# A change to a kernel

A Trainium2 kernel in Tile. Each change is traced through the code before it is run; then its result is given, and at the end why.

## The inputs

From the reference program:

~~~python
D_MODEL = 1024
BATCH = 1
SEQ = 2048
DEPTH = 2
CHUNK = 64
MIX_WIDTH = D_MODEL
ATT_HEADS = 8
ATT_HEAD_DIM = 64
ATT_WIDTH = ATT_HEADS * ATT_HEAD_DIM
LEFT_CHUNKS = 8
BAND = (LEFT_CHUNKS + 1) * CHUNK
REL_CLIP = 256
RET_HEADS = 4
RET_HEAD_DIM = 128
RET_WIDTH = RET_HEADS * RET_HEAD_DIM
SPLIT_WIDTHS = (ATT_WIDTH, ATT_WIDTH, ATT_WIDTH, ATT_WIDTH,
                RET_WIDTH, RET_WIDTH, RET_WIDTH, RET_WIDTH)
IN_WIDTH = sum(SPLIT_WIDTHS)
EPS = 1e-6
ROPE_BASE = 10000.0
NEG_INF = -1e30
kernel_name = "hybrid_chunked_attn_retention"
_drawn_inputs = setup_inputs
def setup_inputs(seed: int = 0) -> dict:
    key = jax.random.key(seed)
    kx, kg, ki, ko, kb, kf = jax.random.split(key, 6)
    x = jax.random.normal(kx, (BATCH, SEQ, D_MODEL), jnp.float32)
    positions = jnp.arange(SEQ, dtype=jnp.int32)
    norm_gain = 1.0 + 0.02 * jax.random.normal(kg, (DEPTH, D_MODEL), jnp.float32)
    w_in = jax.random.normal(ki, (DEPTH, D_MODEL, IN_WIDTH), jnp.float32) * D_MODEL ** -0.5
    w_out = jax.random.normal(ko, (DEPTH, MIX_WIDTH, D_MODEL), jnp.float32) * MIX_WIDTH ** -0.5
    rel_bias = 0.1 * jax.random.normal(kb, (DEPTH, ATT_HEADS, 2 * REL_CLIP + 1), jnp.float32)
    final_gain = 1.0 + 0.02 * jax.random.normal(kf, (D_MODEL,), jnp.float32)
    return {"x": x, "positions": positions, "norm_gain": norm_gain, "w_in": w_in,
            "w_out": w_out, "rel_bias": rel_bias, "final_gain": final_gain}
def setup_inputs(seed=0):
    import zlib
    import numpy as np
    out = dict(_drawn_inputs(seed))
    spreads = {}
    factors = {'rel_bias': 8.0, 'final_gain': 2.703}
    for name, (base, spread) in spreads.items():
        noise = np.random.default_rng([zlib.crc32(name.encode()), seed]).standard_normal(out[name].shape)
        drawn = base * np.exp(spread * noise) if base else spread * noise
        out[name] = __import__('jax').numpy.asarray(drawn.astype(out[name].dtype))
    for name, factor in factors.items():
        out[name] = (out[name] * factor).astype(out[name].dtype)
    return out
~~~

## The kernel

This version passes the check below. Parts that the changes do not touch are left out, as marked.

~~~python
from contextlib import ExitStack
import concourse.bass as bass
import concourse.tile as tile
from concourse import mybir
from concourse.masks import make_identity
from concourse._compat import with_exitstack
F16 = mybir.dt.float16
BF16 = mybir.dt.bfloat16
F32 = mybir.dt.float32
I32 = mybir.dt.int32
AF = mybir.ActivationFunctionType
ALU = mybir.AluOpType
AX = mybir.AxisListType
PSUM = bass.MemoryType.PSUM
DRAM = bass.MemoryType.DRAM
P = 128
EPS = 1e-6
HALF_PI = 1.5707963267948966
RELW = 767
NEG = -1e20
LN_PSC = 10 * 0.6931471805599453
@with_exitstack
def hybrid_trunk(ctx: ExitStack, tc: tile.TileContext, x, pos, gain, gcol, w_in, w_out, rel, fgain,
                 invf, dmask, dcol, out):
    nc = tc.nc
    SEQ, D = x.shape
    DEPTH = w_in.shape[0]
    KT = D // P
    NT = SEQ // P
    NS = SEQ // 512
    NSW = 4
    act, dve, pool, pe, sp = nc.scalar, nc.vector, nc.gpsimd, nc.tensor, nc.sync
    E = mybir.EngineType
    ctx.enter_context(tc.manual_schedule(engines={E.PE, E.Activation, E.DVE, E.Pool}))
    cp = ctx.enter_context(tc.tile_pool(name="cp", bufs=1))
    b1 = ctx.enter_context(tc.tile_pool(name="b1", bufs=1))
    b2 = ctx.enter_context(tc.tile_pool(name="b2", bufs=2))
    b3 = ctx.enter_context(tc.tile_pool(name="b3", bufs=3))
    hp = ctx.enter_context(tc.tile_pool(name="hp", bufs=NS))
    w4 = ctx.enter_context(tc.tile_pool(name="w4", bufs=3))
    gp = ctx.enter_context(tc.tile_pool(name="gp", bufs=5))
    dp = ctx.enter_context(tc.tile_pool(name="dp", bufs=1, space=DRAM))
    psD = ctx.enter_context(tc.tile_pool(name="psD", bufs=2, space=PSUM))
    psS = ctx.enter_context(tc.tile_pool(name="psS", bufs=1, space=PSUM))
    psR = ctx.enter_context(tc.tile_pool(name="psR", bufs=4, space=PSUM))
    quarter = cp.tile([P, 1], F32, tag="warm", name="quarter")
    pool.memset(quarter, HALF_PI)
    rdc = cp.tile([P, 4], F32, tag="rdc", name="rdc")
    act.activation(rdc[:, 0:1], quarter, AF.Sin)
    ones = cp.tile([P, 1], BF16, tag="ones", name="ones")
    pool.memset(ones, 1.0)
    ident = cp.tile([P, P], F32, tag="ident", name="ident")
    make_identity(nc, ident)
    mhalf = cp.tile([P, 1], F32, tag="mhalf", name="mhalf")
    pool.memset(mhalf, -0.5)
    invf_sb = cp.tile([P, 1], F32, tag="invf", name="invf_sb")
    gsb = cp.tile([P, DEPTH * KT], F32, tag="gsb", name="gsb")
    dcs = cp.tile([P, 12], F32, tag="dcs", name="dcs")
    y_d = [dp.tile([P, D], F32, tag=f"y_d{t}", name=f"y_d{t}") for t in range(NT)]
    x_d = [dp.tile([P, D], F32, tag=f"x_d{t}", name=f"x_d{t}") for t in range(NT)]
    tab_d = [dp.tile([2, P, 512], F32, tag=f"tab{n}", name=f"tab{n}") for n in range(NS)]
    TWO_PI = 6.283185307179586
    P1 = TWO_PI * 4096.0
    PA, PB, PC, PD = 25600.0, 134.0, 1.921875, 84.0 / 16384.0
    PE_ = P1 - PA - PB - PC - PD
    QA = 6.28125
    QB = round((TWO_PI - QA) * 2.0 ** 21) / 2.0 ** 21
    QC = TWO_PI - QA - QB
    MAGIC = 12582912.0
    PI_CL = 3.14159250259399414
# ... lines 71 to 77 left out
        def mulsub(dst, kk, c):
            dve.scalar_tensor_tensor(out=dst, in0=kk, scalar=-c, in1=dst, op0=ALU.mult, op1=ALU.add)
        def rnd(dst, src, mul):
            dve.tensor_scalar(dst, src, mul, MAGIC, op0=ALU.mult, op1=ALU.add)
            dve.tensor_scalar(dst, dst, -MAGIC, None, op0=ALU.add)
# ... lines 83 to 114 left out
    TAB_STEPS = 18
    class St:
        pass
    def norm_scale(sq, nm, ig=None, k=14):
        e = b2.tile([P, 1], I32, tag="p2e", name=f"e{nm}")
        s = b2.tile([P, 1], I32, tag="p2s", name=f"s{nm}", bufs=8)
        i = b2.tile([P, 1], I32, tag="p2i", name=f"i{nm}", bufs=12)
        dve.tensor_scalar(e, sq.bitcast(I32), 24, 23, op0=ALU.logical_shift_right, op1=ALU.logical_shift_left)
        dve.tensor_scalar(s, e, -1.0, float((190 + k) << 23), op0=ALU.mult, op1=ALU.add)
        dve.tensor_scalar(i, e, float((64 - k) << 23), None, op0=ALU.add)
        if ig is not None:
            dve.tensor_tensor(i.bitcast(F32), i.bitcast(F32), ig, op=ALU.mult)
        return s.bitcast(F32), i.bitcast(F32)
    gains = {}
    def gain_load(l):
        g = gains.setdefault(l, St())
        g.b = cp.tile([P, D], F32, tag="gb", name=f"gb{l}")
        sp.dma_start(g.b, gain[l:l + 1, :].to_broadcast([P, D]))
    def gain_scale(l):
        g = gains.setdefault(l, St())
        small = lambda tag, w=1, t=F32: b2.tile([P, w], t, tag=tag, name=f"{tag}{l}", bufs=1)
        m, gk = small("gsq", KT), small("gsk", KT)
# ... lines 137 to 142 left out
        g.i = b2.tile([P, 1], F32, tag="gi", name=f"gi{l}")
# ... lines 144 to 155 left out
        g.m = b2.tile([P, 1], F32, tag="gm", name=f"gm{l}")
        g.e = b2.tile([P, 1], F32, tag="ge", name=f"ge{l}")
        g.s = b2.tile([P, 1], I32, tag="gv", name=f"gv{l}", bufs=1)
# ... lines 159 to 164 left out
    def mul_cols(tag, a, b, c, nm, bufs=3):
        t_ = b2.tile([P, 1], F32, tag=tag, name=f"{tag}{nm}", bufs=bufs)
        act.activation(t_, a, AF.Copy, scale=c)
        if b is not None:
            act.activation(t_, t_, AF.Copy, scale=b[:, 0:1])
        return t_
    hT = {}
    ring = {}
    def squares(xt, nm, junk):
        ss = b2.tile([P, 1], F32, tag="ss", name=f"ss{nm}", bufs=4)
        act.activation(junk, xt, AF.Square, accum_out=ss)
        return ss
    def rms_of(ss, m, e, nm):
        dve.tensor_scalar(ss, ss, m, e, op0=ALU.mult, op1=ALU.add)
        rs = b2.tile([P, 1], F32, tag="rs", name=f"rs{nm}", bufs=4)
        pool.tensor_tensor(rs, ss, mhalf, op=ALU.pow)
        return rs
    def hT_of(l, n):
        if (l, n) not in hT:
            hT[l, n] = (hp.tile([P, KT, 512], F16, tag="hTh", name=f"hTh{l}_{n}"),
                        hp.tile([P, KT, 512], F16, tag="hTl", name=f"hTl{l}_{n}"))
        return hT[l, n]
    def row_pair(nm):
        return (b2.tile([P, 1280], F16, tag="sc", name=f"rh{nm}")[:, 0:D],
                b2.tile([P, 1280], F16, tag="pq", name=f"rl{nm}")[:, 0:D])
    def rows_hi(rows, xt, s_=None):
        act.activation(rows[0], xt, AF.Copy, scale=1.0 if s_ is None else s_[:, 0:1])
    def rows_lo(rows, xt, s_=None):
        if s_ is None:
            dve.tensor_tensor(rows[1], xt, rows[0], op=ALU.subtract)
        else:
            dve.scalar_tensor_tensor(out=rows[1], in0=xt, scalar=s_[:, 0:1], in1=rows[0], op0=ALU.mult, op1=ALU.subtract)
    def transpose_rows(rows, dh, dl):
        sp.dma_start_transpose(out=dh, in_=rows[0])
        sp.dma_start_transpose(out=dl, in_=rows[1])
    class Tok:
        def __init__(self, t, xt, rows):
            self.t, self.x, self.rows, self.nm = t, xt, rows, f"n0_{t}"
            self.hh, self.hl = (h_[:, :, t % 4 * P:(t % 4 + 1) * P] for h_ in hT_of(0, t // 4))
        def sq(self):
            self.ss = b2.tile([P, 1], F32, tag="ss", name=f"ss{self.nm}", bufs=4)
            act.activation(self.hh, self.x.rearrange("p (k c) -> p k c", c=P), AF.Square, accum_out=self.ss)
        def rs(self):
            m, e = (gains[0].m, gains[0].e) if self.rows else (2.0 ** -20 / D, 2.0 ** -20 * EPS)
            self.r = rms_of(self.ss, m, e, self.nm)
        def mul(self):
            dve.scalar_tensor_tensor(out=self.x, in0=self.x, scalar=self.r[:, 0:1], in1=gains[0].b, op0=ALU.mult,
                                     op1=ALU.mult)
        def tr(self):
            self.pt = []
            for h in range(2):
                pt = psR.tile([P, KT // 2, P], F32, tag="small", name=f"pt{self.nm}_{h}")
                for kt in range(KT // 2):
                    c = (h * KT // 2 + kt) * P
                    pe.transpose(pt[:, kt, :], self.x[:, c:c + P], ident)
                self.pt.append(pt)
        def hi(self):
            if self.rows:
                self.rw = (self.rows[:, 0:D], self.rows[:, D:2 * D])
                act.activation(self.rw[0], self.x, AF.Copy)
                return
            for h in range(2):
                act.activation(self.hh[:, h * KT // 2:(h + 1) * KT // 2, :], self.pt[h], AF.Copy,
                               scale=gains[0].s[:, 0:1])
        def lo(self):
            if self.rows:
                dve.tensor_tensor(self.rw[1], self.x, self.rw[0], op=ALU.subtract)
                return
            for h in range(2):
                ks = slice(h * KT // 2, (h + 1) * KT // 2)
                dve.scalar_tensor_tensor(out=self.hl[:, ks, :], in0=self.pt[h], scalar=gains[0].s[:, 0:1],
                                         in1=self.hh[:, ks, :], op0=ALU.mult, op1=ALU.subtract)
        def dma(self):
            transpose_rows(self.rw, self.hh, self.hl)
    TSEC = (0, 1, 4, 5)
    VSEC = (2, 6, 3, 7)
    def load_sec(src, nm, halves=False):
        v = src.rearrange("(k p) c -> p k c", p=P)
        if not halves:
            st = w4.tile([P, KT, P], F32, tag="w4", name=f"st{nm}")
            sp.dma_start(st, v)
            return [(st, 0, KT)]
        h = KT // 2
        st = [b2.tile([P, 3 - i, 512], F16, tag=("rot2", "rot3")[i], name=f"st{nm}_{i}") for i in range(2)]
        st = [t_[:, 0:2].rearrange("p a c -> p (a c)").bitcast(F32).rearrange("p (k c) -> p k c", c=P) for t_ in st]
        for i in range(2):
            sp.dma_start(st[i], v[:, i * h:(i + 1) * h, :])
        return [(st[i], i * h, (i + 1) * h) for i in range(2)]
    keep = lambda i: i
    def sumsq(sts, nm, dst):
        m1 = b2.tile([P, len(sts)], F32, tag="m1", name=f"m1{nm}", bufs=4)
        for i, (st, k0, k1) in enumerate(sts):
            act.activation(st if dst is None else dst[:, k0:k1, :], st, AF.Square, accum_out=m1[:, i:i + 1])
        if len(sts) == 2:
            dve.tensor_tensor(m1[:, 0:1], m1[:, 0:1], m1[:, 1:2], op=ALU.add)
        return m1[:, 0:1]
    def lowp(m1, nm):
        mb = b2.tile([P, 1], BF16, tag="mb", name=f"mb{nm}", bufs=4)
        dve.tensor_copy(mb, m1)
        return mb
    def allsum(mb, nm, lo=2.0 ** -60, ps=None):
        if ps is None:
            ps = psR.tile([P, 512], F32, tag="small", name=f"ms{nm}")
        pe.matmul(ps[:, 0:1], ones.to_broadcast([P, P]), mb, start=True, stop=True)
        m2 = b2.tile([P, 1], F32, tag="m2", name=f"m2{nm}")
        dve.tensor_scalar(m2, ps[:, 0:1], lo, None, op0=ALU.max)
        return m2
    def convert(sts, dh, dl, s_):
        for (st, k0, k1) in sts:
            act.activation(dh[:, k0:k1, :], st, AF.Copy, scale=s_[:, 0:1])
        yield
        for (st, k0, k1) in sts:
            dve.scalar_tensor_tensor(out=dl[:, k0:k1, :], in0=st, scalar=s_[:, 0:1], in1=dh[:, k0:k1, :],
                                     op0=ALU.mult, op1=ALU.subtract)
        yield
# ... lines 280 to 282 left out
    def T_units(g, iv, nm, j):
        if j == 1:
            g.c = mul_cols("c", iv[0], iv[1], 2.0 ** 9, nm)
            g.nc = mul_cols("nc", g.c, None, -1.0, nm)
            g.ci = b2.tile([P, 1], F32, tag="ci", name=f"ci{nm}", bufs=3)
            dve.reciprocal(g.ci, g.c)
        if j == 3:
            g.qk = mul_cols("qk", iv[2], iv[3], 1.0, nm)
            dve.tensor_scalar(g.msk, g.msk, g.rd, 2.0 ** (-7 - g.s), op0=ALU.mult, op1=ALU.mult)
    class Sections:
        def __init__(self, l, s, g, halves=False):
            g.msk = b2.tile([P, P], F32, tag="msk", name=f"msk{l}_{s}")
            sp.dma_start(g.msk, dmask[:, s, :])
            g.rd, g.s = rdc[:, s:s + 1], s
            self.l, self.s, self.g, self.halves = l, s, g, halves
            self.nm = f"T{l}_{s}"
            self.sts, self.sq, self.iv, self.sv = [], [None] * 4, [None] * 4, [None] * 4
            g.h = b3.tile([P, 4, KT, P], F16, tag="wh", name=f"wh{self.nm}")
            g.l = b3.tile([P, 4, KT, P], F16, tag="wl", name=f"wl{self.nm}")
        def load(self, j):
            o = TSEC[j] * 512 + self.s * P
            self.sts.append(load_sec(w_in[self.l, :, o:o + P], f"{self.nm}{j}", self.halves))
        def square(self, j):
            nm = f"{self.nm}{j}"
            self.sq[j] = lowp(sumsq(self.sts[j], nm, self.g.h[:, j]), nm)
        def scale(self, j):
            nm = f"{self.nm}{j}"
            self.sv[j], self.iv[j] = norm_scale(allsum(self.sq[j], nm), nm, gains[self.l].i)
        def split(self, j):
            g, iv, nm = self.g, self.iv, self.nm
            yield from convert(self.sts[j], g.h[:, j], g.l[:, j], self.sv[j])
            g.tdone = j + 1
            T_units(g, iv, nm, j)
    def prep_T(l, s, g, halves=False, w=None):
        w = w or Sections(l, s, g, halves)
        w.load(0)
        yield
        for j in range(4):
            if j < 3:
                w.load(j + 1)
            yield
            w.square(j)
            yield
            yield
            yield
            w.scale(j)
            yield from w.split(j)
# ... lines 330 to 344 left out
    def prep_V(l, s, g):
        nm = f"V{l}_{s}"
        g.vh = b3.tile([P, KT, 512], F16, tag="wh", name=f"wh{nm}")
        g.vl = b3.tile([P, KT, 512], F16, tag="wl", name=f"wl{nm}")
        c0 = s * P
        sts = []
        def ld(j):
            o = VSEC[j] * 512 + c0
            sts.append(load_sec(w_in[l, :, o:o + P], f"{nm}{j}"))
        def sq(j):
            return sumsq(sts[j], f"{nm}{j}", g.vh[:, :, j * P:(j + 1) * P])
        def cv(j, s_):
            return convert(sts[j], g.vh[:, :, j * P:(j + 1) * P], g.vl[:, :, j * P:(j + 1) * P], s_)
        def rest(k):
            for _ in range(k):
                yield
        ld(0)
        ld(1)
        yield
        iv = [None] * 3
        m1 = [None] * 2
        for j in range(2):
            yield
            m1[j] = lowp(sq(j), f"{nm}{j}")
            yield from rest(3)
            m = allsum(m1[j], f"{nm}{j}")
            sv, iv[j] = norm_scale(m, f"{nm}{j}", gains[l].i)
            yield from cv(j, sv)
            ld(2 + j)
        yield from rest(1)
        m2 = sq(2)
        yield
        yield from rest(1)
        m3 = sq(3)
        dve.tensor_tensor(m2, m2, m3, op=ALU.add)
        m2 = lowp(m2, f"{nm}2")
        yield
        yield from rest(2)
        m = allsum(m2, f"{nm}2")
        sv, iv[2] = norm_scale(m, f"{nm}2", gains[l].i)
        for _ in V_units(l, s, g, iv, nm):
            pass
        yield from cv(2, sv)
        yield from cv(3, sv)
        g.vdone = 4
    def prep_V_next(l, g):
        nm = f"V{l}_0"
# ... lines 392 to 394 left out
        for j in (2, 3):
            st = b2.tile([P, KT, P], F32, tag="q", name=f"st{nm}{j}")
# ... lines 397 to 399 left out
        g.vh = b3.tile([P, KT, 512], F16, tag="wh", name=f"wh{nm}")
        g.vl = b3.tile([P, KT, 512], F16, tag="wl", name=f"wl{nm}")
# ... lines 402 to 410 left out
        for j in (2, 0, 1):
            sv, iv[j] = norm_scale(allsum(m[j], f"{nm}{j}"), f"{nm}{j}", gains[l].i)
            for i in ((2, 3) if j == 2 else (j,)):
                yield from convert(sts[i], hi[i], lo[i], sv)
        yield from V_units(l, 0, g, iv, nm)
        g.vdone = 4
    def prep_Omax(l, go):
        nm = f"O{l}"
        mm = b2.tile([P, 1], F32, tag="omax", name=f"omax{nm}")
        st = load_sec(w_out[l, :, 0:P], f"{nm}m0")
# ... lines 421 to 434 left out
        go.os = b2.tile([P, 1], F32, tag="o_s", name=f"o_s{l}")
        go.oi = b2.tile([P, 1], F32, tag="o_i", name=f"o_i{l}")
# ... lines 437 to 439 left out
    def prep_O(l, c, g, go):
        nm = f"O{l}_{c}"
        g.vh = b3.tile([P, KT, 512], F16, tag="wh", name=f"wh{nm}")
        g.vl = b3.tile([P, KT, 512], F16, tag="wl", name=f"wl{nm}")
        sts = [load_sec(w_out[l, :, c * 512:c * 512 + P], f"{nm}0")]
        yield
        for j in range(4):
            if j < 3:
                o = c * 512 + (j + 1) * P
                sts.append(load_sec(w_out[l, :, o:o + P], f"{nm}{j + 1}"))
            yield from convert(sts[j], g.vh[:, :, j * P:(j + 1) * P], g.vl[:, :, j * P:(j + 1) * P], go.os)
    toep = {}
    NH = 4 * 2 * DEPTH
    rel_d = dp.tile([NH, RELW + 1], F32, tag="rel_d", name="rel_d")
    def rel_reverse():
        c8 = (RELW + 1) // P
        rl = b2.tile([P, D], F32, tag="q", name="rl")
        rt = b1.tile([P, c8, NH], F32, tag="dT", name="rt")
        anti = b1.tile([P, KT, P], F16, tag="ktok", name="anti").rearrange("p k c -> p (k c)").bitcast(F32)[:, 0:P]
# ... lines 459 to 464 left out
        ps = psR.tile([P, c8, NH], F32, tag="small", name="rlt")
# ... lines 466 to 469 left out
        for hf in range(2):
            pr = psR.tile([P, c8 // 2, P], F32, tag="small", name=f"rlr{hf}")
# ... lines 472 to 477 left out
    def bias_scratch(l, s):
        for hh in range(2):
            h = 2 * s + hh
            d = dp.tile([P * RELW], F32, tag=f"toep{h % 4}", name=f"toep{l}_{h}")
            i = sp.dma_start(d.rearrange("(p w) -> p w", w=RELW),
                             rel_d[l * 8 + h:l * 8 + h + 1, 1:RELW + 1].to_broadcast([P, RELW]))
            if (l, s) != (0, 0):
                tc.keep_in_program_order(i)
            toep[l, h] = d
        yield
    def bias_tiles(l, s, g):
        g.bias = []
        for hh in range(2):
            h = 2 * s + hh
            bt = b3.tile([P, 640], F32, tag="bias", name=f"bias{l}_{h}")
# ... lines 493 to 502 left out
    def in_turn(i):
        if not ring.get("free"):
            return
        tc.keep_in_program_order(i)
    def flow(k=0):
        if len(pipe) > k:
            pipe.pop(0)()
    deferred = []
    def later(k, fn):
        deferred.append([k, fn])
    def tick():
        due = []
        for d in deferred:
            d[0] -= 1
            if d[0] <= 0:
                due.append(d)
        for d in due:
            deferred.remove(d)
            d[1]()
    def in_order(apart, terms):
        return [(kt, w) for w in terms for kt in range(KT)] if apart else [(kt, w) for kt in range(KT) for w in terms]
    def dense_T(l, s, n, g, st):
        hh, hl = hT[l, n]
        nm = f"{l}_{s}_{n}"
        st.tabc = b1.tile([P, 512], F32, tag="tabc", name=f"tabc{nm}")
        st.tabs = b1.tile([P, 512], F32, tag="tabs", name=f"tabs{nm}")
        def tab_load():
            while n not in tab_done:
                pull(1)
            in_turn(sp.dma_start(st.tabc, tab_d[n][0]))
            in_turn(sp.dma_start(st.tabs, tab_d[n][1]))
        first = (l, s, n) == (0, 0, 0)
        def soon(fn):
            if first:
                fn()
            else:
                later(1, fn)
        def evacuate(j, ps):
            if j == 0:
                st.q = b2.tile([P, 2, 2, 512], F16, tag="q", name=f"q{nm}")
                qq = b1.tile([P, 2, 512], F16, tag="qq", name=f"qq{nm}")
                act.activation(qq[:, 0, :], ps, AF.Copy, scale=2.0 ** -16)
                def q_rest():
                    dve.scalar_tensor_tensor(out=qq[:, 1, :], in0=ps, scalar=2.0 ** -16, in1=qq[:, 0, :], op0=ALU.mult,
                                             op1=ALU.subtract)
                    soon(q_copies)
                def q_copies():
                    for hx in range(2):
                        for half in range(2):
                            in_turn(sp.dma_start(st.q[half * 64:half * 64 + 64, hx], qq[hx * 64:hx * 64 + 64]))
                soon(q_rest)
            elif j == 1:
                st.k = b3.tile([P, 2, 512], F16, tag="k", name=f"k{nm}")
                kk = b1.tile([P, 2, 512], F16, tag="swp", name=f"kk{nm}")
                kh, kl = kk[:, 0, :], kk[:, 1, :]
                act.activation(kh, ps, AF.Copy, scale=2.0 ** -16)
                def k_rest():
                    dve.scalar_tensor_tensor(out=kl, in0=ps, scalar=2.0 ** -16, in1=kh, op0=ALU.mult, op1=ALU.subtract)
                    sp.dma_start(st.k[0:64, 0, :], kh[0:64, :])
                    sp.dma_start(st.k[64:128, 1, :], kh[64:128, :])
                    sp.dma_start(st.k[64:128, 0, :], kl[0:64, :])
                    sp.dma_start(st.k[0:64, 1, :], kl[64:128, :])
                soon(k_rest)
            else:
                w = 5 - j
                rot = b2.tile([P, w, 512], F16, tag=f"rot{j}", name=f"rot{nm}_{j}")
                if j == 2:
                    raw = rot[:, 1:3].rearrange("p a c -> p (a c)").bitcast(F32)
                else:
                    raw = b1.tile([P, 512], F32, tag="qq", name=f"raw{nm}")
                act.activation(raw, ps, AF.Copy, scale=2.0 ** -16)
                def swap(rot=rot, raw=raw, j=j):
                    swp = b1.tile([P, 512], F32, tag="swp", name=f"swp{nm}_{j}")
                    sp.dma_start(swp[0:64, :], raw[64:128, :])
                    sp.dma_start(swp[64:128, :], raw[0:64, :])
                    def turn():
                        pool.tensor_tensor(raw, raw, st.tabc, op=ALU.mult)
                        pool.tensor_tensor(swp, swp, st.tabs, op=ALU.mult)
                        pool.tensor_tensor(raw, raw, swp, op=ALU.add)
                    def upper():
                        act.activation(rot[:, 0], raw, AF.Copy)
                    def lower():
                        dve.tensor_tensor(rot[:, 1], raw, rot[:, 0], op=ALU.subtract)
                    def third():
                        act.activation(rot[:, 2], rot[:, 0], AF.Copy, scale=2.0 ** -11)
                    def tokens():
                        st.kt = b1.tile([P, KT, P], F16, tag="ktok", name=f"kt{nm}")
                        sp.dma_start_transpose(out=st.kt, in_=rot.rearrange("p a c -> p (a c)"))
# ... lines 591 to 606 left out
        if first:
            ps = [psD.tile([P, 512], F32, tag="dense", name=f"dT{nm}_{j}") for j in range(2)]
# ... lines 609 to 619 left out
        for j in range(2 if first else 0, 4):
            if j == 2 and not first:
                tab_load()
            if first:
                ps = psR.tile([P, 512], F32, tag="small", name=f"dT{nm}_{j}")
            else:
                ps = psD.tile([P, 512], F32, tag="dense", name=f"dT{nm}_{j}")
# ... lines 627 to 629 left out
            for kt, (w_, h_) in in_order(j == 0, ((g.h, hh), (g.l, hh), (g.h, hl))):
                pe.matmul(ps, w_[:, j, kt, :], h_[:, kt, :], start=(m == 0), stop=(m == 23))
                m += 1
                if m in (8, 16) or (m == 24 and first):
                    yield
            evacuate(j, ps)
            yield
    def dense_V(l, s, n, g, st):
        hh, hl = hT[l, n]
        nm = f"{l}_{s}_{n}"
        st.v = b3.tile([P, 4, 2, 129], F16, tag="v", name=f"v{nm}")
        pool.memset(st.v[:, :, :, 64:65], 1.0)
        st.rv, st.g = [], []
        while g.vdone < 4:
            pull(1)
        for a in range(4):
            ps = psD.tile([P, 512], F32, tag="dense", name=f"dV{nm}_{a}")
            m = 0
            for kt, (w_, h_) in in_order(a == 0, ((g.vh, hh), (g.vh, hl), (g.vl, hh))):
                pe.matmul(ps, h_[:, kt, a * P:(a + 1) * P], w_[:, kt, :], start=(m == 0), stop=(m == 23))
                m += 1
                if m in (8, 16):
                    yield
            rv = gp.tile([P, 3, P], F16, tag="rv", name=f"rv{nm}_{a}")
            gt = gp.tile([P, 256], F32, tag="gt", name=f"gt{nm}_{a}")
            pv_ = ps[:, 0:P].rearrange("p (h d) -> p h d", h=2)
            vh_ = st.v[:, a, :, 0:64]
            act.activation(vh_, pv_, AF.Copy, scale=2.0 ** -16)
            act.activation(gt, ps[:, 256:512], AF.Tanh, scale=g.ugh[:, 0:1])
            act.activation(rv[:, 0], ps[:, P:256], AF.Copy, scale=g.urv[:, 0:1])
            act.activation(rv[:, 2], rv[:, 0], AF.Copy, scale=2.0 ** -11)
            def rests(a=a, ps=ps, pv_=pv_, vh_=vh_, rv=rv, gt=gt):
                dve.scalar_tensor_tensor(out=st.v[:, a, :, 65:129], in0=pv_, scalar=2.0 ** -16, in1=vh_,
                                         op0=ALU.mult, op1=ALU.subtract)
                dve.scalar_tensor_tensor(out=rv[:, 1], in0=ps[:, P:256], scalar=g.urv[:, 0:1], in1=rv[:, 0],
                                         op0=ALU.mult, op1=ALU.subtract)
                dve.scalar_tensor_tensor(out=gt, in0=gt, scalar=1.0, in1=ps[:, 256:512], op0=ALU.add, op1=ALU.mult)
            later(1, rests)
            st.rv.append(rv)
            st.g.append(gt)
            yield
    def attention(l, s, n, g, st, prev):
# ... lines 672 to 676 left out
        def qk(a, hx):
# ... lines 678 to 683 left out
            S = psS.tile([P, 1024], F32, tag="S", name=f"S{u.nm}")
            cs = slice(a * P, (a + 1) * P)
            cuts = sorted({0, nb} | {j for j in range(nb) if u.kts[j] == (st, 0) or j == 4})
            for j0, j1 in zip(cuts, cuts[1:]):
                q_, a_ = u.kts[j0]
# ... lines 689 to 692 left out
            v = b2.tile([P, 640], F32, tag="sc", name=f"sc{u.nm}")[:, 0:w]
            m = b2.tile([P, 1], F32, tag="mq", name=f"mq{u.nm}")
# ... lines 695 to 698 left out
            pq = b2.tile([P, 1280], F16, tag="pq", name=f"pq{u.nm}")
            act.activation(pq[:, 0:w], v, AF.Copy)
            pool.tensor_tensor(pq[:, w:2 * w], v, pq[:, 0:w], op=ALU.subtract)
            u.p = b2.tile([P, 10, P], F16, tag="pT", name=f"pT{u.nm}")[:, 0:2 * nb, :]
            later(1, lambda: sp.dma_start_transpose(out=u.p, in_=pq[:, 0:2 * w]))
            return u
        def pv(u):
            t = 4 * n + u.a
            o = psR.tile([P, 512], F32, tag="small", name=f"o{u.nm}")
# ... lines 708 to 712 left out
            def out_():
                rl = b2.tile([P, 1], F32, tag="rl", name=f"rl{u.nm}")
                dve.reciprocal(rl, o[:, 64:65])
                dve.tensor_tensor(rl, rl, g.ka, op=ALU.mult)
                if u.hx == 0:
                    ya[u.a] = b2.tile([P, P], F32, tag="ya", name=f"ya{u.nm}")
                y = ya[u.a]
                vs = slice(u.hx * 64, u.hx * 64 + 64)
                dve.scalar_tensor_tensor(out=y[:, vs], in0=o[:, 0:64], scalar=rl[:, 0:1], in1=st.g[u.a][:, vs],
                                         op0=ALU.mult, op1=ALU.mult)
                if u.hx == 1:
                    later(1, lambda: in_turn(sp.dma_start(y_d[t][:, s * P:(s + 1) * P], y)))
# ... lines 725 to 736 left out
    def products(out_, pairs):
        for i, (w_, m_) in enumerate(pairs):
            pe.matmul(out_, w_, m_, start=(i == 0), stop=(i + 1 == len(pairs)))
    def upper_of(dst, src):
        act.activation(dst[:, 0], src, AF.Copy, scale=2.0 ** -11)
    def rest_of(dst, src):
        dve.scalar_tensor_tensor(out=dst[:, 1], in0=dst[:, 0], scalar=-2.0 ** 11, in1=src, op0=ALU.mult, op1=ALU.add)
    def retention(l, s, n, g, st):
        for a in range(4):
# ... lines 746 to 749 left out
            r1 = psR.tile([P, 512], F32, tag="small", name=f"r1{nm}")
            products(r1[:, 0:P], [(st.rk[:, i, cs], st.rq[:, j, cs]) for i, j in ((0, 0), (0, 1), (1, 0))])
            dT = b1.tile([P, 2, P], F16, tag="dT", name=f"dT{nm}")
            later(1, lambda r1=r1: dve.tensor_tensor(r1[:, P:2 * P], r1[:, 0:P], g.msk, op=ALU.mult))
            later(2, lambda dT=dT, r1=r1: upper_of(dT, r1[:, P:2 * P]))
            later(3, lambda dT=dT, r1=r1: rest_of(dT, r1[:, P:2 * P]))
            yield
            r2 = psR.tile([P, 512], F32, tag="small", name=f"r2{nm}")
            rv = st.rv[a]
            terms = [(dT[:, 0], rv[:, 0]), (dT[:, 0], rv[:, 1])]
            if t > 0:
                sh = ring["halves"]
                terms += [(st.rq[:, 0, cs], sh[:, 0]), (st.rq[:, 1, cs], sh[:, 0]), (st.rq[:, 2, cs], sh[:, 1])]
            products(r2[:, 0:P], terms + [(dT[:, 1], rv[:, 2])])
            if not last:
                kh, kl = st.kt[:, a, :], st.kt[:, 4 + a, :]
                products(r2[:, P:2 * P], [(kh, rv[:, 0]), (kh, rv[:, 1]), (kl, rv[:, 0])])
                if t == 0:
                    ring["state"] = b1.tile([P, P], F32, tag="state", name=f"state{nm}")
                ns = ring["state"]
                sh = ring["halves"] = b1.tile([P, 2, P], F16, tag="sh", name=f"sh{nm}")
                def add(r2=r2, ns=ns, t=t):
                    if t > 0:
                        dve.scalar_tensor_tensor(out=ns, in0=r2[:, P:2 * P], scalar=2.0 ** (-7 - s), in1=ns,
                                                 op0=ALU.mult, op1=ALU.add)
                    else:
                        dve.tensor_scalar(ns, r2[:, P:2 * P], 2.0 ** (-7 - s), None, op0=ALU.mult)
# ... lines 777 to 780 left out
            ss = b2.tile([P, 1], F32, tag="rss", name=f"rss{nm}")
            def root(ss=ss):
                dve.tensor_scalar(ss, ss, g.ra[:, 0:1], g.re[:, 0:1], op0=ALU.mult, op1=ALU.add)
                pool.tensor_tensor(ss, ss, mhalf, op=ALU.pow)
            def fin(t=t, a=a, r2=r2, ss=ss, nm=nm):
                y = b1.tile([P, P], F32, tag="yr", name=f"yr{nm}")
                dve.scalar_tensor_tensor(out=y, in0=r2[:, 0:P], scalar=ss[:, 0:1], in1=st.g[a][:, P:256],
                                         op0=ALU.mult, op1=ALU.mult)
                later(1, lambda: in_turn(sp.dma_start(y_d[t][:, 512 + s * P:512 + (s + 1) * P], y)))
# ... lines 790 to 794 left out
    def y_load(l, t):
        u = St()
        u.nm = f"y{l}_{t}"
        u.t = t
        if t < 8:
            u.y = w4.tile([P, D], F32, tag="w4", name=f"yy{u.nm}")
        else:
            u.y = b2.tile([P, D], F32, tag="q", name=f"yy{u.nm}")
        sp.dma_start(u.y, y_d[t])
        return u
    def x_load(l, u):
        if l + 1 == DEPTH or u.t < 12:
            f = (hT[l, 0] if l + 1 == DEPTH else hT_of(l + 1, NS - 1))[u.t // 2 % 2].rearrange("p k c -> p (k c)").bitcast(F32)
            u.x = f[:, u.t % 2 * D:(u.t % 2 + 1) * D]
        else:
            u.x = w4.tile([P, D], F32, tag="w4", name=f"xx{u.nm}")
        sp.dma_start(u.x, x[u.t * P:(u.t + 1) * P, :] if l == 0 else x_d[u.t])
    def y_squares(l, u):
        u.m = b2.tile([P, 1], F32, tag="ym", name=f"ym{u.nm}")
        if l + 1 == DEPTH or u.t < 8:
            f = (hT[l, 1] if l + 1 == DEPTH else hT_of(l + 1, NS - 2))[u.t // 2 % 2].rearrange("p k c -> p (k c)")
            u.rows = [f[:, (u.t % 2 * 2 + i) * D:(u.t % 2 * 2 + i + 1) * D] for i in range(2)]
        else:
            u.rows = row_pair(u.nm)
        act.activation(u.rows[0], u.y, AF.Square, accum_out=u.m)
    def y_scale(u, go):
        dve.tensor_scalar(u.m, u.m, 2.0 ** -100, None, op0=ALU.max)
        u.sy, iy = norm_scale(u.m, u.nm)
        u.sc = b2.tile([P, 1], F32, tag="osc", name=f"osc{u.nm}", bufs=4)
        dve.tensor_tensor(u.sc, iy, go.oi, op=ALU.mult)
    def y_turn(u):
        if u.t + 1 == NT:
            u.h, u.lo = (b2.tile([P, 10, P], F16, tag="pT", name=f"y{c}{u.nm}")[:, 0:KT, :] for c in "hl")
        else:
            u.h = b1.tile([P, KT, P], F16, tag=("tabc", "qq")[u.t % 2], name=f"yh{u.nm}")
            u.lo = b1.tile([P, KT, P], F16, tag=("tabs", "swp")[u.t % 2], name=f"yl{u.nm}")
        transpose_rows(u.rows, u.h, u.lo)
    def final(t, xt, at):
        def sq():
            return squares(xt, f"f{t}", psS.tile([P, D], F32, tag="S", name=f"fj{t}"))
        def mul(rs):
            keep(dve.scalar_tensor_tensor(out=xt, in0=xt, scalar=rs[:, 0:1], in1=ring["fg"], op0=ALU.mult, op1=ALU.mult))
            sp.dma_start(out[t * P:(t + 1) * P, :], xt)
        r = []
        at(2, lambda: r.append(sq()))
        at(3, lambda: r.append(rms_of(r[0], 1.0 / D, EPS, f"f{t}")))
        at(5, lambda: mul(r[1]))
    def residual(l, t, xt, at, rows, on_pe):
        hh, hl = (h_[:, :, t % 4 * P:(t % 4 + 1) * P] for h_ in hT_of(l, t // 4))
        nm = f"n{l}_{t}"
        u = St()
        def sq():
            u.ss = squares(xt.rearrange("p (k c) -> p k c", c=P), nm, hh)
        def root():
            u.rs = rms_of(u.ss, gains[l].m, gains[l].e, nm)
        def mul():
            u.x = xt if on_pe or rows else psS.tile([P, D], F32, tag="S", name=f"xn{nm}")
            dve.scalar_tensor_tensor(out=u.x, in0=xt, scalar=u.rs[:, 0:1], in1=gains[l].b, op0=ALU.mult, op1=ALU.mult)
        def turn():
            u.p = psS.tile([P, KT, P], F32, tag="S", name=f"pt{nm}")
            for kt in range(KT):
                pe.transpose(u.p[:, kt, :], xt[:, kt * P:(kt + 1) * P], ident)
        def upper():
            if on_pe:
                act.activation(hh, u.p, AF.Copy)
            else:
                u.rows = rows or row_pair(nm)
                rows_hi(u.rows, u.x)
        def lower():
            if on_pe:
                dve.tensor_tensor(hl, u.p, hh, op=ALU.subtract)
            else:
                rows_lo(u.rows, u.x)
        at(2, sq)
        at(3, root)
# ... lines 870 to 879 left out
    def final_half(t, xt, c):
        lo, hi = xt[:, 0:512], xt[:, 512:1024]
        junk = psS.tile([P, D], F32, tag="S", name=f"fj{t}_{c}")
        ss = b2.tile([P, 1], F32, tag="ss", name=f"ssf{t}_{c}", bufs=4)
# ... lines 884 to 890 left out
        rs = b2.tile([P, 1], F32, tag="rs", name=f"rsf{t}", bufs=4)
        pool.tensor_tensor(rs, ss, mhalf, op=ALU.pow)
        dve.scalar_tensor_tensor(out=hi, in0=hi, scalar=rs[:, 0:1], in1=ring["fg"][:, 512:1024], op0=ALU.mult,
                                 op1=ALU.mult)
        act.activation(lo, lo, AF.Copy, scale=rs[:, 0:1])
        sp.dma_start(out[t * P:(t + 1) * P, :], xt)
    def wout_first(l, go, us):
        us.append(y_load(l, 0))
        x_load(l, us[0])
        us.append(y_load(l, 1))
        u, v = us
        for fns in ((), (lambda: y_squares(l, u),), (lambda: y_scale(u, go),), (lambda: rows_hi(u.rows, u.y, u.sy),),
                    (lambda: rows_lo(u.rows, u.y, u.sy), lambda: y_squares(l, v)), (lambda: y_turn(u), lambda: y_scale(v, go)),
                    (lambda: rows_hi(v.rows, v.y, v.sy),), (lambda: rows_lo(v.rows, v.y, v.sy),)):
            yield
            for fn in fns:
                fn()
        yield
    def wout(l, go, gc, us, wT=None):
# ... lines 910 to 914 left out
        for r in range(6 * NT):
            T, i = divmod(r, 6)
            t, c = halves[r // 3]
            u = us[t]
            if ring["att_done"] and i % 3 == 1:
                flow()
            for fn in events.pop(r, ()):
                fn()
            hurry = T + 3 == NT and not end
            if i == 0 and 0 < T < NT - 1 and (end or T + 2 < NT):
                rows_lo(us[T + 1].rows, us[T + 1].y, us[T + 1].sy)
            if (i == 1 and T + 1 < NT and (end or T + 2 < NT)) or (i == 5 and hurry):
                y_turn(us[T + 1 if i == 1 else T + 2])
            if i == 0 and T + 2 < NT:
                us.append(y_load(l, T + 2))
            if i == 1 and T + 1 < NT:
                x_load(l, us[T + 1])
            if T + 2 < NT:
                v = us[T + 2]
                if i == 3 - hurry:
                    y_squares(l, v)
                if i == 4 - hurry:
                    y_scale(v, go)
                if i == 5 - hurry:
                    rows_hi(v.rows, v.y, v.sy)
                    if hurry:
                        rows_lo(v.rows, v.y, v.sy)
            if i % 3 == 0:
                ps = psD.tile([P, 512], F32, tag="dense", name=f"dO{l}_{t}_{c}")
# ... lines 944 to 947 left out
            if i % 3 == 2:
                xs = u.x[:, c * 512:(c + 1) * 512]
                keep(dve.scalar_tensor_tensor(out=xs, in0=ps, scalar=u.sc[:, 0:1], in1=xs, op0=ALU.mult, op1=ALU.add))
                if end and t + 1 == NT:
                    final_half(t, u.x, c)
                if c == 1:
                    at = lambda k, fn, r=r: events.setdefault(r + k, []).append(fn)
                    if not end:
                        sp.dma_start(x_d[t], u.x)
                        rows = [w_[:, 2 + t % 2].rearrange("p k c -> p (k c)") for w_ in (wT.g.h, wT.g.l)]
                        residual(l + 1, t, u.x, at, rows if t < 4 else None, 4 < t < 12 and t % 4 > 0)
                    elif t + 1 < NT:
                        final(t, u.x, at)
            yield
        rest = [fn for r in sorted(events) for fn in events[r]]
        push((fn() for fn in rest), len(rest))
        yield
    bg = []
    tab_done = set()
    def push(gen, steps):
        bg.append([gen, steps])
    def pull(k):
        for _ in range(k):
            while bg:
                try:
                    next(bg[0][0])
                    bg[0][1] -= 1
                    break
                except StopIteration:
                    bg.pop(0)
    def drain(gen):
        for _ in gen:
            pass
    groups = {}
    def grp(l, s):
        if (l, s) not in groups:
            groups[l, s] = Grp()
        return groups[l, s]
    def run(gen, att, thirds):
        left = thirds
        for _ in gen:
            tick()
            if att[0] is not None and next(att[0], att) is att:
                att[0] = None
            ring["att_done"] = att[0] is None
            todo = sum(max(b[1], 0) for b in bg)
            if todo == 0 and bg:
                todo = 1
            if bg:
                pull(min(-(-todo // max(left, 1)), todo))
            left -= 1
    def norms_from_input(ts, spaces, rows, tab):
        def load(k):
            u = us[k]
            u.x = spaces[k] if spaces else w4.tile([P, D], F32, tag="w4", name=f"xin{u.t}")
            if not spaces:
                sp.dma_start(u.x, x[u.t * P:(u.t + 1) * P, :])
        def sq(k):
            u = us[k]
            u.h = [h_[:, :, u.t % 4 * P:(u.t % 4 + 1) * P] for h_ in hT_of(0, u.t // 4)]
            u.ss = squares(u.x.rearrange("p (k c) -> p k c", c=P), u.nm, u.h[0])
        def root(k):
            us[k].rs = rms_of(us[k].ss, gains[0].m, gains[0].e, us[k].nm)
        def mul(k):
            u = us[k]
            dve.scalar_tensor_tensor(out=u.x, in0=u.x, scalar=u.rs[:, 0:1], in1=gains[0].b, op0=ALU.mult, op1=ALU.mult)
        def hi(k):
            us[k].rows = rows[k % 2]
            rows_hi(us[k].rows, us[k].x)
        def lo(k):
            rows_lo(us[k].rows, us[k].x)
        def dma(k):
            transpose_rows(us[k].rows, *us[k].h)
        us = []
        for t in ts:
            u = St()
            u.t, u.nm = t, f"n0_{t}"
            us.append(u)
        plan = {0: [lambda: load(0)]}
        add = lambda r, fn, k: plan.setdefault(r, []).append(lambda: fn(k))
# ... lines 1028 to 1039 left out
    xa = b3.tile([P, 2, D], F32, tag="wh", name="xa")
    xb = b3.tile([P, 2, D], F32, tag="wl", name="xb")
    xs0 = [xa[:, 0, :], xa[:, 1, :], xb[:, 0, :], xb[:, 1, :]]
    states = {}
    st0 = states[0, 0, 0] = St()
    g00 = grp(0, 0)
    sp_order = tc.manual_schedule(engines={E.SP})
    sp_order.__enter__()
    def x_in(t):
        sp.dma_start(xs0[t], x[t * P:(t + 1) * P, :])
    def go_on(*gens):
        for g_ in gens:
            next(g_, None)
    class Scales:
        used = 0
        def __init__(self, nm, w):
            self.nm, self.w = nm, w
            self.m = b2.tile([P, 2], F32, tag="qm", name=f"m1{nm}", bufs=5)[:, 0:w]
        def sq(self, k, src, dst):
            act.activation(dst, src, AF.Square, accum_out=self.m[:, k:k + 1])
        def lp(self):
            self.mb = b2.tile([P, 2], BF16, tag="qb", name=f"mb{self.nm}")[:, 0:self.w]
            dve.tensor_copy(self.mb, self.m)
        def sc(self):
# ... lines 1064 to 1067 left out
            if w == 2 and nm == "V2":
                ps_, w = b2.tile([P, 1], F32, tag="m2", name=f"m2s{nm}"), 1
                dve.tensor_reduce(ps_, ps, axis=AX.X, op=ALU.add)
                ps = ps_
            m2, e, s_, i_ = (b2.tile([P, 2], (F32, I32, I32, I32)[i], tag=f"q{i}", name=f"sc{i}{nm}",
# ... lines 1073 to 1076 left out
            dve.tensor_scalar(i_, e, float(50 << 23), None, op0=ALU.add)
            dve.tensor_scalar(i_.bitcast(F32), i_.bitcast(F32), gains[0].i[:, 0:1], None, op0=ALU.mult)
            self.s = [s_.bitcast(F32)[:, k:k + 1] for k in range(w)]
            self.i = [i_.bitcast(F32)[:, k:k + 1] for k in range(w)]
    far = [hT_of(0, n) for n in (0, 1, NS - 1, NS - 2)][2:]
    late = [h_.rearrange("p k c -> p (k c)").bitcast(F32)[:, i * D:(i + 1) * D] for f in far for h_ in f for i in range(2)]
    vst = [late[4 + j].rearrange("p (k c) -> p k c", c=P) for j in range(4)]
    x_in(0)
    sp.dma_start(gsb, gcol)
    W = Sections(0, 0, g00, False)
    W.load(0)
    gains[0] = St()
    gain_load(0)
    x_in(1)
    sp.dma_start(invf_sb, invf)
    t0 = tables(0, [gp.tile([P, 256], F32, tag="gt", name=f"wk{i}") for i in range(4)])
# ... lines 1093 to 1109 left out
    ms0 = psS.tile([P, D], F32, tag="S", name="ms0")
# ... lines 1111 to 1113 left out
    g00.vh = b3.tile([P, KT, 512], F16, tag="wh", name="whV0_0")
    g00.vl = b3.tile([P, KT, 512], F16, tag="wl", name="wlV0_0")
# ... lines 1116 to 1118 left out
    of = {"W0": ("W0", 0), "W1": ("W1", 0), "W2": ("W2", 0), "W3": ("W2", 1),
          "V0": ("V0", 0), "V1": ("V0", 1), "V2": ("V2", 0), "V3": ("V2", 1)}
    def parts(n):
        j = int(n[1])
        if n[0] == "W":
            return W.sts[j][0][0], g00.h[:, j], g00.l[:, j]
        return vst[j], g00.vh[:, :, j * P:(j + 1) * P], g00.vl[:, :, j * P:(j + 1) * P]
    def scale_of(n):
        sc, k = of[n]
        return scs[sc].s[min(k, len(scs[sc].s) - 1)]
    def sec_sq(n):
        scs[of[n][0]].sq(of[n][1], parts(n)[0], parts(n)[1])
    def sec_hi(n):
        act.activation(parts(n)[1], parts(n)[0], AF.Copy, scale=scale_of(n))
    def sec_lo(n):
        dve.scalar_tensor_tensor(out=parts(n)[2], in0=parts(n)[0], scalar=scale_of(n), in1=parts(n)[1],
                                 op0=ALU.mult, op1=ALU.subtract)
    g00.tdone = 4
    def T_un():
        dve.reciprocal(rdc, dcs[:, 0:4])
        for j in (2, 3, 1):
            T_units(g00, [scs["W0"].i[0], scs["W1"].i[0]] + scs["W2"].i, "T0_0", j)
    vu = []
    def V_un():
        if not vu:
            vu.append(V_units(0, 0, g00, scs["V0"].i + scs["V2"].i, "V0_0"))
        next(vu[0])
# ... lines 1146 to 1149 left out
    for t in range(8):
        for f in ("sq", "rs", "mul", "tr", "hi", "lo", "dma"):
            steps[f"x{f}{t}"] = getattr(xk[t], f)
    for n in of:
# ... lines 1154 to 1157 left out
    def do(names):
        for nm in names.split():
            steps[nm]()
    def rounds(lists):
        for names in lists:
            do(names)
            yield
# ... lines 1165 to 1168 left out
    g00.vdone = 4
    push(rounds(["xhi4 xrs5 xrs6", "xlo4 xmul5 xrs7", "xdma4 xhi5 xmul6 bt", "xlo5 xhi6", "xdma5 xlo6 xmul7", "xdma6 xhi7",
                 "xlo7", "xdma7 bt", "x8 u", "u x8 bt", "u u x8", "u u x8 bt"]), 12)
    att = [None]
    for l in range(DEPTH):
        gO = [Grp(), Grp()]
        go = Grp()
        for s in range(NSW):
            g = grp(l, s)
            for n in range(NS):
                first = (l, s, n) == (0, 0, 0)
                if not first:
                    st = St()
                    states[l, s, n] = st
                    dT = dense_T(l, s, n, g, st)
                else:
                    st = st0
                if n == 0 and not first:
                    bs, bt = bias_scratch(l, s), bias_tiles(l, s, g)
                    later(1, lambda bs=bs: next(bs))
                    for k in (6, 10, 17, 21):
                        later(k, lambda bt=bt: next(bt))
                if (l, s) == (0, 0) and 0 < n < NS - 1:
                    if n == 1:
                        push(t1, TAB_STEPS - 7)
                    pairs = [xs0[0], w4.tile([P, D], F32, tag="w4", name="rows8") if n == 1 else xs0[1]]
                    pairs = [(w_[:, 0:D], w_[:, D:2 * D]) for w_ in (r_.bitcast(F16) for r_ in pairs)]
                    push(norms_from_input(range(4 * n + 4, 4 * n + 8), late[0:4] if n == 1 else None, pairs,
                                          tables(n + 1, [xs0[n + 1][:, i * 256:(i + 1) * 256] for i in range(4)])), 21)
                if (l, s, n) == (0, 1, 1):
                    for l_ in range(1, DEPTH):
                        gr = gain_scale(l_)
                        later(2, lambda gr=gr: next(gr))
                        later(10, lambda gr=gr: next(gr))
                        later(18, lambda gr=gr: next(gr))
                if n == (NS - 1 if (l, s) == (0, 0) else 1):
                    if s + 1 < NSW:
                        push(prep_T(l, s + 1, grp(l, s + 1)), 25)
                    else:
                        push(prep_O(l, 0, gO[0], go), 9)
                if n == NS - 1 and s == 1 and l + 1 < DEPTH:
                    gain_load(l + 1)
                if not first:
                    run(dT, att, 10 if n == 0 else 14 if (l, s, n) == (0, 0, NS - 1) else 22 if (l, s) == (0, 0) else 24)
                if n == NS - 1 and s == NSW - 1:
                    us = []
                    push(wout_first(l, go, us), 10)
                if n == 2 and s == 2:
                    push(prep_Omax(l, go), 13)
                if n == NS - 1:
                    if s + 1 < NSW:
                        push(prep_V(l, s + 1, grp(l, s + 1)), 23)
                    else:
                        push(prep_O(l, 1, gO[1], go), 9)
                run(dense_V(l, s, n, g, st), att, 24 if n == NS - 1 and s < NSW - 1 else 12)
                if first:
                    sp_order.__exit__(None, None, None)
                    ring["free"] = True
                if att[0] is not None:
                    drain(att[0])
                att = [attention(l, s, n, g, st, states.get((l, s, n - 1)))]
        pull(1000)
        if l + 1 == DEPTH:
            ring["fg"] = b3.tile([P, D], F32, tag="wh", name="fg")
            sp.dma_start(ring["fg"], fgain.to_broadcast([P, D]))
        wT = Sections(l + 1, 0, grp(l + 1, 0), True) if l + 1 < DEPTH else None
        wo = wout(l, go, gO, us, wT)
        def rounds_of(k):
            run((next(wo) for _ in range(k)), att, k)
        rounds_of(30)
        if l + 1 < DEPTH:
            push(prep_T(l + 1, 0, grp(l + 1, 0), True, wT), 21)
            rounds_of(36)
            pull(1000)
            pV = prep_V_next(l + 1, grp(l + 1, 0))
            next(pV)
            rounds_of(18)
            next(pV)
            rounds_of(6 * NT - 90)
            push(pV, 13)
        else:
            rounds_of(6 * NT - 36)
        run(wo, att, 15)
def _consts():
    import numpy as np
# ... lines 1254 to 1286 left out
def kernel(**inputs):
# ... lines 1288 to 1294 left out
    for name, a in arrays_of(inputs).items():
        arrays[f"in_{name}_dram"] = a
        args.append(nc.dram_tensor(f"in_{name}_dram", a.shape, _mybir.dt.from_np(a.dtype), kind="ExternalInput").ap())
    shape = arrays["in_x_dram"].shape
    args.append(nc.dram_tensor("out_0_dram", shape, _mybir.dt.from_np(_np.dtype("float32")), kind="ExternalOutput").ap())
# ... lines 1300 to 1304 left out
~~~

## The check

Each version is built for the chip and then run in the instruction-level simulator with its race detector on. The run must end, and the outputs must be finite and agree with the reference within bounds. A version can fail by a data race, a semaphore race, a deadlock, NaN or inf, wrong values, a read of memory that it has not written, or a refusal by the build. The simulator fills memory that was never written with NaN and refuses most reads of bytes that still belong to an earlier tile. Tile gives a tile its slot at its first write; tiles of one tag take their slots in the order in which the code first writes them, while other ready work may be reordered; a deadlock over slots is found when the kernel is built.

## Change 1, to the kernel above

~~~diff
--- before.py
+++ after.py
@@ -1010,12 +1010,13 @@
             us[k].rs = rms_of(us[k].ss, gains[0].m, gains[0].e, us[k].nm)
         def mul(k):
             u = us[k]
-            dve.scalar_tensor_tensor(out=u.x, in0=u.x, scalar=u.rs[:, 0:1], in1=gains[0].b, op0=ALU.mult, op1=ALU.mult)
+            u.xn = psS.tile([P, D], F32, tag="S", name=f"xi{u.nm}")
+            dve.scalar_tensor_tensor(out=u.xn, in0=u.x, scalar=u.rs[:, 0:1], in1=gains[0].b, op0=ALU.mult, op1=ALU.mult)
         def hi(k):
             us[k].rows = rows[k % 2]
-            rows_hi(us[k].rows, us[k].x)
+            rows_hi(us[k].rows, us[k].xn)
         def lo(k):
-            rows_lo(us[k].rows, us[k].x)
+            rows_lo(us[k].rows, us[k].xn)
         def dma(k):
             transpose_rows(us[k].rows, *us[k].h)
         us = []
~~~

### Trace

1. The diff, hunk by hunk.
 - `mul(k)` of `norms_from_input` makes `u.xn = psS.tile([P, D], F32, tag="S")` and writes the product there instead of in place over `u.x`.
 - `hi(k)` reads `xn` on ScalarE through `rows_hi`.
 - `lo(k)` reads `xn` on VectorE through `rows_lo`. `dma(k)` is unchanged.
 - Touched: pool `psS`, tag "S", bufs=1. No index or shape of an SBUF buffer changes.

2. Does PSUM still fit? "S" already holds `[P, 1024]` F32, which is 4096 bytes, two banks. `psD` has 2 banks and `psR` has 4. The total is 8 and the new tile with D = 1024 is the same size, so no bank is added.

3. Are the operands legal? The product writes fp32 into PSUM from `u.x` and `gains[0].b`, both SBUF. `rows_hi` reads PSUM on ScalarE. `rows_lo` calls `tensor_tensor(rows[1], xt, rows[0])` with one PSUM input, since `rows[0]` is SBUF. VectorE may take one PSUM tensor input, so this stands. GpSimd never touches `xn`.

4. Who writes `xn` before its readers? `mul(k)` writes all 1024 columns of 128 partitions, and `hi` and `lo` read exactly those, under `us[k].xn`. The arithmetic is fp32 either way, so values agree. `u.x` is no longer overwritten. Its bytes, `late[0:4]` for n=1 and `w4` tiles for n=2, are read last by `mul`, which only shortens their use.

5. When does the generator run? It is pushed for (l,s)=(0,0) with n=1 and n=2, tokens 8..11 and 12..15, with 21 steps. `run` takes, per trip, `tick()`, then `next(att[0], att)`, then `pull(...)`. At n=1 `att` is `attention(0,0,0,...)`; at n=2 it is that of n=1. Background steps are thus interleaved with attention steps.

6. What else uses tag "S" then? `qk(a, hx)` makes `S = psS.tile([P, 1024], F32, tag="S")`, written by TensorE and consumed on the way to `v`, whose copy to `pq` is issued in the same `qk`. There are up to 8 units (4 a by 2 hx) per n. Before the change, in this window, only these tiles used the slot, each opened and consumed around one `qk`.

7. What order binds? `tc.manual_schedule(engines={E.PE, E.Activation, E.DVE, E.Pool})` keeps TensorE, ScalarE, VectorE and Pool in the order written. Suppose one `qk` falls between `mul(k)` and `lo(k)`:
 - The first matmul into S needs the only slot, so it waits for the last reader of `xn`, which is `lo(k)` on VectorE.
 - The evacuation of S toward `v` and `m` is written before `lo(k)`. If VectorE does it, `lo(k)` stands behind an instruction that waits for the matmul. If ScalarE does it, a later `hi(k)` can stand behind it in the same way.
 - Either way matmul waits for `lo(k)`, and `lo(k)` waits for the matmul. The circle has no exit.

8. Do `mul` and `lo` lie in one background step? The plan (lines 1028 to 1039) and part of `qk` (lines 695 to 698) are left out. What is printed: separate functions hung on rounds through `add(r, fn, k)`, `rows[k % 2]` alternating, and a 21-step budget. The sibling list runs "xlo4 xmul5", "xhi5 xmul6", "xlo5 xhi6", so there `mul`, `hi` and `lo` of one token are two rounds apart.

9. First trips at n=1: if the `t1` tables (11 steps) and 21 norm steps stand in `bg`, todo is at least 32 and `left` is 22, so ceil(32/22) = 2 steps are pulled per trip. A span from mul to lo over three rounds cannot always sit inside one trip of two pulls. An attention step then falls in between. At n=2 todo is about 21, giving one pull per trip, so every three-round span has two attention steps inside. With 8 `qk` units over roughly 24 trips and four tokens, a collision is very likely.

10. A second way to the same circle: if `mul(k+1)` is written before `lo(k)`, VectorE's `mul(k+1)` waits for a slot freed by its own later `lo(k)`. The sibling order "xmul6" before "xlo5" has exactly this shape, and there the product is written in place, so nothing waits. The left-out plan decides whether it occurs here.

11. Is `residual` evidence of safety? It puts `xn` in "S" only for tokens neither `on_pe` nor with `rows`, in the `wout` phase with its own spacing. That says nothing of an interleaving with live `qk` steps in (0,0).

12. Weighing: space, legality, first writes and values close. The one-slot tag held across background rounds does not; it meets `qk` or the next token's `mul`. Tile orders accesses itself, so a race is not expected. The forecast is a slot deadlock, found when the kernel is built, with the unseen plan as the remaining doubt.

Verdict before the run: it deadlocks (chance of passing: 14 in 100).

### Result

The version deadlocked.

~~~text
DeadlockException: Deadlock detected!
Tile msk0_2_4062 (needed by I-4063, InstDMACopy from kernel.py::295) is waiting for a slot of tag 'msk' of pool 'b2' (bufs=2); all of that tag's slots are held by msk0_0_156, msk0_1_2471.
Tile gb1_5460 (needed by I-5461, InstDMACopy from kernel.py::132) is waiting for a slot of tag 'gb' of pool 'cp' (bufs=1); all of that tag's slots are held by gb0_162.
Tile hTh1_3_11644 (needed by I-11646, InstDMACopy from kernel.py::811) is waiting for a slot of tag 'hTh' of pool 'hp' (bufs=4); all of that tag's slots are held by hTh0_0_146, hTh0_1_148, hTh0_2_152, hTh0_3_150.
Tile S0_0_0_1_1_1194 (needed by I-1195, InstMatmult from kernel.py::691) is waiting for a slot of tag 'S' of pool 'psS' (bufs=1); all of that tag's slots are held by xin0_8_1176.
If the tiles on a line above must be live at the same time, raise bufs= for their tag or give some of them another tag.
  line 1301, in kernel: with _tile.TileContext(nc) as tc:
~~~

## Trying a fix

Steps 7 and 8 found this fault. The line on tag 'S' of pool 'psS' (bufs=1) gives step 7's pair: S0_0_0_1_1_1194, needed by the matmul I-1195, waits for the slot that xin0_8_1176 holds. The other lines, on 'msk', 'gb' and 'hTh', likely follow. The repair must let no background step end with `xn` unread.

~~~diff
--- before.py
+++ after.py
@@ -1010,12 +1010,13 @@
             us[k].rs = rms_of(us[k].ss, gains[0].m, gains[0].e, us[k].nm)
         def mul(k):
+            us[k].rows = rows[k % 2]
+        def hi(k):
             u = us[k]
-            u.xn = psS.tile([P, D], F32, tag="S", name=f"xi{u.nm}")
-            dve.scalar_tensor_tensor(out=u.xn, in0=u.x, scalar=u.rs[:, 0:1], in1=gains[0].b, op0=ALU.mult, op1=ALU.mult)
-        def hi(k):
-            us[k].rows = rows[k % 2]
-            rows_hi(us[k].rows, us[k].xn)
+            xn = psS.tile([P, D], F32, tag="S", name=f"xi{u.nm}")
+            dve.scalar_tensor_tensor(out=xn, in0=u.x, scalar=u.rs[:, 0:1], in1=gains[0].b, op0=ALU.mult, op1=ALU.mult)
+            rows_hi(u.rows, xn)
+            rows_lo(u.rows, xn)
         def lo(k):
-            rows_lo(us[k].rows, us[k].xn)
+            pass
         def dma(k):
             transpose_rows(us[k].rows, *us[k].h)
~~~

The product, `rows_hi` and `rows_lo` now stand together in `hi(k)`, so no `qk` and no other token's product comes between the first write of `xn` and its last read. PSUM stays at 8 banks. `rows[0]` was already overwritten in `hi(k)`, so an earlier `dma` of that pair should precede it. The remaining risk is a left-out line of `qk` that reads S in a later step, or another fault behind this one; both seem small. Chance of passing: 87 in 100.

The patched version passed the check.

The run confirms that one background step holding the product and both reads of `xn` removes the deadlock; the patched version was not run on a chip. The patch cures the fault and keeps the PSUM product. It gives up the separate rounds: `mul(k)` only picks `rows`, and `lo(k)` is empty. "The repair must let no background step end with `xn` unread" asks more than is needed, even while `xn` stays in tag "S": a step may end so if no instruction that waits for another S tile stands ahead of the remaining reads in the kept order.

## Why change 1 failed

The rule that decides the case is that, in a one-slot tag, the next tile's first write waits for the last read of the tile before it, so that read must not stand, in the order that the engines keep, behind an instruction that itself waits for the next tile. It comes from `bufs=1` on `psS` and from `manual_schedule`.

Before the change the product was written over `u.x`, so these norm steps claimed no S slot. The message does not name the blocking reader.

On a chip. The build stops while the instructions are being ordered, so no program exists and nothing reaches a chip.

The trace in hindsight. The forecast was right, and step 7 decided it. Its VectorE branch rested on left-out evacuation lines; the printed `pq` copy on ScalarE supports the other branch where the `qk` is written before `hi(k)`. Steps 8 and 10 leaned on the sibling rounds list because the plan is left out. The result settles step 9's doubt: an attention step did fall in between, at token 8, the first of the n=1 batch. Step 10's second circle, `mul(k+1)` ahead of `lo(k)`, is not what the message shows, as the waiting tile is an attention S. The patched version still takes an S slot for each token, but its product and both reads stand in one `hi(k)`, so neither circle can form there.

To carry over. When background work interleaved with a manually ordered main stream is moved into a tag with bufs=1, check whether any other use of that tag can be written between the new tile's first write and its last read, and whether a remaining read then stands behind an instruction that waits for that use.
